# A change to a kernel

A Trainium2 kernel in Tile. Each change is traced through the code before it is run; then its result is given, and at the end why.

## The inputs

From the reference program:

~~~python
D_MODEL = 1024
BATCH = 1
SEQ = 512
DEPTH = 2
HEAD_DIM = 64
SWA_Q_HEADS = 8
SWA_KV_HEADS = 2
WINDOW = 128
BLOCK = 128
DIFF_HEADS = 4
DIFF_QK_DIM = 64
DIFF_V_DIM = 2 * DIFF_QK_DIM
D_FF = ((8 * D_MODEL // 3 + 127) // 128) * 128
CONV_WIDTH = 3
ROPE_THETA = 10000.0
EPS = 1e-6
NEG = -1e30
SWA_Q = SWA_Q_HEADS * HEAD_DIM
SWA_KV = SWA_KV_HEADS * HEAD_DIM
DIFF_Q = DIFF_HEADS * 2 * DIFF_QK_DIM
DIFF_V = DIFF_HEADS * DIFF_V_DIM
IN_COLS = SWA_Q + 2 * SWA_KV + 2 * DIFF_Q + DIFF_V
MIX_WIDTH = SWA_Q + DIFF_V
kernel_name = "hybrid_swa_sink_diffattn_convglu"
_drawn_inputs = setup_inputs
def setup_inputs(seed: int = 0) -> dict:
    key = jax.random.key(seed)
    ks = jax.random.split(key, 20)
    f32 = jnp.float32
    nrm = lambda k, shp, sc: jax.random.normal(k, shp, f32) * sc
    L = DEPTH
    return {
        "x": nrm(ks[0], (BATCH, SEQ, D_MODEL), 1.0),
        "g_attn": 1.0 + nrm(ks[1], (L, D_MODEL), 0.02),
        "w_in": nrm(ks[2], (L, D_MODEL, IN_COLS), D_MODEL ** -0.5),
        "qn_a": 1.0 + nrm(ks[3], (L, HEAD_DIM), 0.02),
        "kn_a": 1.0 + nrm(ks[4], (L, HEAD_DIM), 0.02),
        "sink": nrm(ks[5], (L, SWA_Q_HEADS), 0.5),
        "qn_b": 1.0 + nrm(ks[6], (L, DIFF_QK_DIM), 0.02),
        "kn_b": 1.0 + nrm(ks[7], (L, DIFF_QK_DIM), 0.02),
        "lq1": nrm(ks[8], (L, DIFF_QK_DIM), 0.1),
        "lk1": nrm(ks[9], (L, DIFF_QK_DIM), 0.1),
        "lq2": nrm(ks[10], (L, DIFF_QK_DIM), 0.1),
        "lk2": nrm(ks[11], (L, DIFF_QK_DIM), 0.1),
        "subln": 1.0 + nrm(ks[12], (L, DIFF_V_DIM), 0.02),
        "w_out": nrm(ks[13], (L, MIX_WIDTH, D_MODEL), MIX_WIDTH ** -0.5),
        "g_ffn": 1.0 + nrm(ks[14], (L, D_MODEL), 0.02),
        "w_up": nrm(ks[15], (L, D_MODEL, 2 * D_FF), D_MODEL ** -0.5),
        "conv_w": nrm(ks[16], (L, CONV_WIDTH, D_FF), CONV_WIDTH ** -0.5),
        "conv_b": nrm(ks[17], (L, D_FF), 0.02),
        "w_down": nrm(ks[18], (L, D_FF, D_MODEL), D_FF ** -0.5),
    }
def setup_inputs(seed=0):
    import zlib
    import numpy as np
    out = dict(_drawn_inputs(seed))
    spreads = {}
    factors = {'qn_a': 8.0,
     'kn_a': 8.0,
     'sink': 8.0,
     'qn_b': 4.513,
     'kn_b': 4.176,
     'lq1': 4.022,
     'lk2': 3.483,
     'subln': 4.042,
     'g_ffn': 3.007,
     'conv_b': 4.45}
    for name, (base, spread) in spreads.items():
        noise = np.random.default_rng([zlib.crc32(name.encode()), seed]).standard_normal(out[name].shape)
        drawn = base * np.exp(spread * noise) if base else spread * noise
        out[name] = __import__('jax').numpy.asarray(drawn.astype(out[name].dtype))
    for name, factor in factors.items():
        out[name] = (out[name] * factor).astype(out[name].dtype)
    return out
~~~

## The kernel

This version passes the check below. Parts that the changes do not touch are left out, as marked.

~~~python
import math
from contextlib import ExitStack
import numpy as np
import concourse.bass as bass
import concourse.tile as tile
from concourse import mybir
from concourse._compat import with_exitstack
F32 = mybir.dt.float32
F32R = mybir.dt.float32r
AF = mybir.ActivationFunctionType
ALU = mybir.AluOpType
AX = mybir.AxisListType.X
P = 128
S = 512
D = 1024
NK = D // P
NT = S // P
DEPTH = 2
HD = 64
D_FF = 2816
NF = D_FF // P
# ... lines 22 to 36 stand in the diff
def kernel_body(
    ctx: ExitStack,
    tc: tile.TileContext,
    xT: bass.AP,
    w_in: bass.AP,
    w_out0: bass.AP,
    w_out1: bass.AP,
    w_up: bass.AP,
    w_down: tuple,
    col_par: bass.AP,
    row_par: bass.AP,
# ... lines 48 to 52 left out
):
# ... lines 54 to 56 left out
    sb = ctx.enter_context(tc.tile_pool(name="sb", bufs=1))
    ps = ctx.enter_context(tc.tile_pool(name="ps", bufs=1, space=PSUM))
    def pair(name):
        return sb.tile([P, 2, S], F32R, tag="pair", bufs=8, name=name)
    def keep(name):
        return sb.tile([P, 2, S], F32R, tag="keep", bufs=10, name=name)
    def hid(name, part):
        return sb.tile([P, S], F32R, tag=f"hid{part}", bufs=NK, name=name)
    def prob(name):
        return sb.tile([P, 2, S], F32R, tag="prob", bufs=4, name=name)
    def tmp(name, n=S):
        return sb.tile([P, S + 16], F32, tag="tmp", bufs=8, name=name)[:, :n]
    def rp(name):
        return sb.tile([P, 2, CW], F32, tag="rp", bufs=RP, name=name)
    def small(name, n):
        return sb.tile([P, n], F32, tag="small", bufs=28, name=name)
    def smp(name, n):
        return sb.tile([P, n], F32, tag="smp", bufs=SMP, name=name)
    def mm(name):
        return ps.tile([P, S], F32, tag="mm", bufs=2, name=name)
    def at(name):
        return ps.tile([P, S], F32, tag="at", bufs=2, name=name)
    def sc2(name):
        return ps.tile([P, 2, S], F32, tag="sc", bufs=1, name=name)
    def accum(name):
        return ps.tile([P, S], F32, tag="acc", bufs=1, name=name)
    def tq(name):
        return ps.tile([P, S], F32, tag="tq", bufs=1, name=name)
    cyc = {"i": 0}
    def wide(name):
        cyc["i"] += 1
        i = cyc["i"] % 5
        return sc2(name)[:, 0] if i == 4 else (mm, at)[i % 2](name)
    def turn(name):
        cyc["i"] += 1
        return (mm, at)[cyc["i"] % 2](name)
    def run(gen):
        for _ in gen:
            pass
# ... lines 96 to 113 stand in the diff
    ident = const.tile([P, P], F32, name="ident")
    cols = const.tile([P, DEPTH, N_COL + 7], F32, name="cols")
    rope_sb = const.tile([P, 2, NT, HD], F32, name="rope_sb")
    mask_sb = const.tile([P, 3 * P], F32, name="mask_sb")
    unit = const.tile([P, 16], F32, name="unit")
    ones, nhalf, warm, gate, zero = (unit[:, i:i + 1] for i in range(5))
    nc.gpsimd.memset(ones, 1.0)
    nc.gpsimd.memset(nhalf, -0.5)
    nc.gpsimd.memset(zero, 0.0)
    c0 = NK
    c1 = c0 + NK
# ... lines 125 to 127 left out
    for l in range(depth):
        for c in range(len(CHUNKS)):
            for u in range(2):
                units.append((w_in[l, c, u], (4, CW), "in" if c < EARLY_IN else "inb"))
        for d in range(4):
            units.append((w_out0[l, d], (8, P), "out"))
        for p in range(2):
            for d in range(2):
                units.append((w_out1[l, p, d], (8, P), "out"))
        for pi, (f0, f1) in enumerate(FF_PARTS):
            for f in range(f0, f1):
                for j in range(2):
                    units.append((w_up[l, f, j], (NK, P), "up"))
            for d in range(NK):
                for u in range(2):
                    units.append((w_down[pi][l, d, u], ((f1 - f0) // 2, P), "down"))
    state = {"emitted": 0, "used": 0}
    ready = []
    def emit_unit():
        i = state["emitted"]
        src, (k, n), kind = units[i]
        raw = sb.tile([P, k, n], F32, tag="wr", bufs=2, name=f"wr{i}")
        hi = sb.tile([P, k, n], F32R, tag="wh", bufs=3, name=f"wh{i}")
        lo = sb.tile([P, k, n], F32R, tag="wl", bufs=3, name=f"wl{i}")
        nc.sync.dma_start(raw, src)
        eng = nc.gpsimd if kind in ("inb", "out") else nc.vector
# ... lines 154 to 158 left out
        eng.tensor_tensor(out=lo, in0=raw, in1=hi, op=ALU.subtract)
# ... lines 160 to 166 left out
        nc.tensor.matmul(acc, lhsT=a[0], rhs=b[0], start=start, stop=False)
        nc.tensor.matmul(acc, lhsT=a[0], rhs=b[1], start=False, stop=False)
        nc.tensor.matmul(acc, lhsT=a[1], rhs=b[0], start=False, stop=stop)
    class Norm:
# ... lines 171 to 176 left out
            self.part = sb.tile([P, S], F32, tag="tab", bufs=3, name=f"{name}_sum")
        def add(self, k, x):
# ... lines 179 to 185 left out
        def square(self, k):
            sq = self.part if k == 0 else tmp(f"{self.name}_q{k}")
            nc.scalar.activation(sq, self.x[k], AF.Square, **({"scale": gate} if self.first else {}))
            if k:
                eng = nc.vector if self.first else nc.gpsimd
                eng.tensor_tensor(out=self.part, in0=self.part, in1=sq, op=ALU.add)
        def rms(self):
            acc = accum(f"{self.name}_ss")
            for t in range(NT):
                nc.tensor.matmul(acc[:, t:t + 1], lhsT=self.part[:, t * P:(t + 1) * P], rhs=ones,
                                 start=True, stop=True)
            v = small(f"{self.name}_v", NT)
            nc.vector.tensor_scalar(out=v, in0=acc[:, 0:NT], scalar1=1.0 / D, scalar2=EPS,
                                    op0=ALU.mult, op1=ALU.add)
            r = small(f"{self.name}_r", NT)
            rsqrt(r, v)
            return r
    def rsqrt(o, i):
        e = nhalf if len(i.shape) == 2 else nhalf.unsqueeze(2)
        nc.gpsimd.tensor_tensor(out=o, in0=i, in1=e.broadcast_to(list(i.shape)), op=ALU.pow)
    def split_out(hi, lo, src):
        split(nc.vector, hi, lo, src)
    nc.scalar.activation(warm, ones, AF.Copy, scale=ones)
# ... lines 209 to 217 left out
    norm = Norm(0, 0, "na0")
    first_banks = []
    for tp in range(2):
# ... lines 221 to 223 left out
    for k in range(NK):
        norm.add(k, x_sb[k])
        raw, hi, lo = (v[:, k % 4] for v in first_w[k // 4])
# ... lines 227 to 235 left out
    for k in range(NK):
        norm.square(k)
    for l in range(depth):
# ... lines 239 to 241 left out
        tabs = [None] * 4
        def make_tabs(which):
            for i in which:
                tabs[i] = sb.tile([P, 2, NT, HD], F32, tag="tab", bufs=3, name=f"tab{l}_{i}")
                g = rows[:, i * HD:(i + 1) * HD]
                nc.gpsimd.tensor_tensor(out=tabs[i][:, 0], in0=rope_sb[:, 0],
                                  in1=g.unsqueeze(1).broadcast_to([P, NT, HD]), op=ALU.mult)
                for h in range(2):
                    gs = rows[:, i * HD + 32 * (1 - h):i * HD + 32 * (1 - h) + 32]
                    nc.gpsimd.tensor_tensor(out=tabs[i][:, 1, :, 32 * h:32 * h + 32],
                                      in0=rope_sb[:, 1, :, 32 * h:32 * h + 32],
                                      in1=gs.unsqueeze(1).broadcast_to([P, NT, 32]), op=ALU.mult)
        make_tabs((1, 0))
        if l:
            make_tabs((2, 3))
        sink = rows[:, 256:264]
        nsink = sb.tile([P, 8], F32, tag="nsink", bufs=2, name=f"nsink{l}")
        nc.vector.tensor_scalar(out=nsink, in0=sink, scalar1=-1.0, scalar2=None, op0=ALU.mult)
        lv = rows[:, 264:264 + 256].rearrange("p (a b d) -> p a b d", a=2, b=2)
        lprod = tmp(f"lprod{l}")[:, :2 * HD]
        lp = lprod.rearrange("p (a d) -> p a d", a=2)
        nc.vector.tensor_tensor(out=lp, in0=lv[:, :, 0], in1=lv[:, :, 1], op=ALU.mult)
        ldot = small(f"ldot{l}", 2)
        nc.vector.tensor_reduce(out=ldot, in_=lp, axis=AX, op=ALU.add)
        lexp = small(f"lexp{l}", 2)
        nc.scalar.activation(lexp, ldot, AF.Exp)
# ... lines 268 to 276 stand in the diff
                bank = alloc(f"pj{l}_{name}_{tp}").rearrange("p (t c) -> p t c", t=2)
                bank = [bank[:, i] for i in range(2)]
                for i in range(2):
                    t = 2 * tp + i
                    for k in range(NK):
# ... lines 282 to 302 stand in the diff
            sv = smp(f"sv_{nm}", 2 * nh).rearrange("p (t h) -> p t h", t=2)
            if rq is None:
                nc.vector.tensor_scalar(out=sv, in0=ss, scalar1=1.0 / HD, scalar2=EPS, op0=ALU.mult, op1=ALU.add)
                rs = smp(f"rs_{nm}", 2 * nh).rearrange("p (t h) -> p t h", t=2)
# ... lines 307 to 336 stand in the diff
        va = (va_t[:, 0], va_t[:, 1])
# ... lines 338 to 367 stand in the diff
        for i in range(4):
            y_hi[i], y_lo[i] = ya[i // 2][0][:, i % 2], ya[i // 2][1][:, i % 2]
        def a_scores(ip, qb):
            kb0, kb1 = max(qb - 1, 0), min(qb + 2, NT)
            n = (kb1 - kb0) * P
# ... lines 373 to 381 stand in the diff
                    for g in range(2):
                        rs = slice(g * HD, (g + 1) * HD)
                        nc.tensor.matmul(sc[g][:, :n], lhsT=q[u][rs, i, qb * P:(qb + 1) * P],
                                         rhs=k[v][rs, kb0 * P:kb1 * P], start=j == 0, stop=j == 2)
                for g in range(2):
                    s = tmp(f"so_{nm}_{i}_{g}")
                    nc.vector.tensor_tensor_reduce(out=s[:, :n], in0=sc[g][:, :n], in1=mask_sb[:, m0:m0 + n],
# ... lines 389 to 395 stand in the diff
            ngm = small(f"ng_{nm}", 4)
            nc.vector.tensor_tensor(out=pairs(mx), in0=pairs(mx), in1=rq, op=ALU.mult)
            nc.vector.scalar_tensor_tensor(out=pairs(ngm), in0=pairs(mx), scalar=-1.0, in1=by_g(nsink),
# ... lines 399 to 445 stand in the diff
            v = keep(f"vb{l}_{half}_{tp}")
            vb[half, tp] = (v[:, 0], v[:, 1])
            for i in range(2):
                o = slice(i * CW, (i + 1) * CW)
                v_out(bank[i], v[:, 0, o], v[:, 1, o], 2 * tp + i)
        b_st = {}
# ... lines 452 to 501 stand in the diff
            for b in range(NT):
# ... lines 503 to 590 stand in the diff
                acc = alloc(f"wo{l}_{p}_{d}")
                for k in range(nk):
# ... lines 593 to 602 stand in the diff
                wh, wl = w[d // 4]
                for i, (a, y) in enumerate(((wh, y_hi), (wl, y_hi), (wh, y_lo))):
# ... lines 605 to 623 stand in the diff
        r_tok2 = norm.rms()
        rps = accum(f"rps{l}")
        for t in range(NT):
            nc.tensor.matmul(rps[:, t * P:(t + 1) * P], lhsT=r_tok2[:, t:t + 1].broadcast_to([P, P]), rhs=ident,
                             start=True, stop=True)
        rb = tmp(f"rb{l}")
        nc.scalar.copy(rb, rps)
        h = norm
        if l + 1 < depth:
            norm = Norm(l + 1, 0, f"na{l + 1}")
        for pi, (f0, f1) in enumerate(FF_PARTS):
            act = []
            for f in range(f0, f1):
                acc = []
                for j in range(2):
                    w = next_unit()
                    a = wide(f"up{l}_{f}_{j}")
                    for k in range(NK):
                        mm3(a, (w[0][:, k, :], w[1][:, k, :]), (h.hi[k], h.lo[k]), k == 0, k == NK - 1)
                    acc.append(a)
                g = tmp(f"gp{l}_{f}", S + 2)
                nc.gpsimd.memset(g[:, 0:1], 0.0)
                nc.gpsimd.memset(g[:, S + 1:S + 2], 0.0)
                nc.vector.tensor_tensor(out=g[:, 1:S + 1], in0=acc[0], in1=rb, op=ALU.mult)
                cv = tmp(f"cv{l}_{f}")
                cw = [cols[:, l, c1 + j * NF + f:c1 + j * NF + f + 1] for j in range(3)]
                nc.scalar.activation(cv, g[:, 1:S + 1], AF.Identity, scale=cw[1], bias=cols[:, l, c2 + f:c2 + f + 1])
                nc.vector.scalar_tensor_tensor(out=cv, in0=g[:, 0:S], scalar=cw[0], in1=cv, op0=ALU.mult, op1=ALU.add)
                nc.vector.scalar_tensor_tensor(out=cv, in0=g[:, 2:S + 2], scalar=cw[2], in1=cv, op0=ALU.mult, op1=ALU.add)
                nc.scalar.activation(cv, cv, AF.Silu)
                nc.gpsimd.tensor_tensor(out=cv, in0=cv, in1=rb, op=ALU.mult)
                nc.vector.tensor_tensor(out=cv, in0=cv, in1=acc[1], op=ALU.mult)
                a = (pair if f % 2 else keep)(f"act{l}_{f}")
                split_out(a[:, 0], a[:, 1], cv)
                act.append((a[:, 0], a[:, 1]))
            last = pi == len(FF_PARTS) - 1
            for d in range(NK):
                acc = wide(f"dn{l}_{pi}_{d}")
                nk = f1 - f0
                for k in range(nk):
# ... lines 664 to 666 left out
                    mm3(acc, (w[0][:, kk, :], w[1][:, kk, :]), act[k], k == 0, k == nk - 1)
                nc.vector.tensor_tensor(out=x_sb[d], in0=x_sb[d], in1=acc, op=ALU.add)
                if last:
                    if l + 1 < depth:
                        norm.add(d, x_sb[d])
                        if d > 1:
                            norm.square(d - 2)
                        if d == NK - 1:
                            norm.square(d - 1)
                            norm.square(d)
                    else:
                        nc.sync.dma_start(out_v[:, d], x_sb[d])
def _lay_out(inp):
    a = {k: np.asarray(v) for k, v in inp.items()}
    L = DEPTH
    o = {}
    o["xT"] = np.ascontiguousarray(a["x"][0].T)
    heads = [np.arange(h * HD, (h + 1) * HD) for h in range(8)]
    perm_a = np.concatenate([np.concatenate([heads[i], heads[4 + i]]) for i in range(4)])
# ... lines 686 to 693 stand in the diff
    w = a["w_out"][:, rows, :].reshape(L, 8, P, NK, P)
    o["w_out0"] = np.ascontiguousarray(
        w[:, :4].reshape(L, 4, P, 4, 2, P).transpose(0, 3, 2, 4, 1, 5).reshape(L, 4, P, 8, P))
    o["w_out1"] = np.ascontiguousarray(
        w[:, 4:].reshape(L, 2, 2, P, 2, 4, P).transpose(0, 1, 4, 3, 5, 2, 6).reshape(L, 2, 2, P, 8, P))
    w = a["w_up"].reshape(L, NK, P, 2, NF, P)
    o["w_up"] = np.ascontiguousarray(w.transpose(0, 4, 3, 2, 1, 5))
    w = a["w_down"].reshape(L, NF, P, NK, P)
    for i, (f0, f1) in enumerate(FF_PARTS):
        o[f"w_down{i}"] = np.ascontiguousarray(
            w[:, f0:f1].reshape(L, 2, (f1 - f0) // 2, P, NK, P).transpose(0, 4, 1, 3, 2, 5))
    col = lambda v: v.reshape(L, -1, P).transpose(2, 0, 1)
    o["col_par"] = np.ascontiguousarray(np.concatenate(
        [col(a["g_attn"]), col(a["g_ffn"]), col(a["conv_w"].reshape(L, -1)), col(a["conv_b"]), col(a["subln"])], axis=2))
    o["row_par"] = np.ascontiguousarray(np.concatenate(
        [a[n] for n in ("qn_a", "kn_a", "qn_b", "kn_b", "sink", "lq1", "lk1", "lq2", "lk2")], axis=1))
    return o
def _shape_constants():
    inv = np.float32(1.0) / (np.float32(10000.0) ** (np.arange(0, HD, 2, dtype=np.float32) / np.float32(HD)))
    ang = np.arange(S, dtype=np.float32)[:, None] * inv[None, :].astype(np.float32)
    c, s = np.cos(ang), np.sin(ang)
    tab = np.stack([np.concatenate([c, c], 1), np.concatenate([-s, s], 1)]).astype(np.float32)
    tab = np.ascontiguousarray(tab.reshape(2, NT, P, HD).transpose(2, 0, 1, 3))
    q = np.arange(P)[:, None]
    k = np.arange(P)[None, :]
    m = np.zeros((P, 3, P), np.float32)
    m[:, 0][k < q] = NEG
    m[:, 2][k > q] = NEG
    return {"rope": tab, "mask": m.reshape(P, 3 * P), "ident": np.eye(P, dtype=np.float32)}
def _build(nc, arrays, depth=DEPTH):
    ap = {n: nc.dram_tensor(n, v.shape, F32, kind="ExternalInput").ap() for n, v in arrays.items()}
    out = nc.dram_tensor("outT", (D, S), F32, kind="ExternalOutput").ap()
# ... lines 726 to 738 left out
~~~

## The check

Each version is built for the chip and then run in the instruction-level simulator with its race detector on. The run must end, and the outputs must be finite and agree with the reference within bounds. A version can fail by a data race, a semaphore race, a deadlock, NaN or inf, wrong values, a read of memory that it has not written, or a refusal by the build. The simulator fills memory that was never written with NaN and refuses most reads of bytes that still belong to an earlier tile. Tile gives a tile its slot at its first write; tiles of one tag take their slots in the order in which the code first writes them, while other ready work may be reordered; a deadlock over slots is found when the kernel is built.

## Change 1, to the kernel above

~~~diff
--- before.py
+++ after.py
@@ -22,15 +22,13 @@
 EPS = 1e-6
 NEG = -1e30
 FF_PARTS = ((0, 12), (12, 22))
-CHUNKS = ("akv", "aq0", "aq1", "bv0", "bq0", "bk0", "bv1", "bq1", "bk1")
+CHUNKS = ("akv", "aq0", "aq1", "bq0", "bk0", "bv0", "bq1", "bk1", "bv1")
 CW = 256
-ATT = 92.0
 AHEAD = 3
-LAG = 2
 RP = 4
 SMP = 12
 EARLY_IN = 4
-FIRST_MM = 1
+FIRST_MM = 3
 N_COL = NK + NK + 3 * NF + NF + 1
 N_ROW = 4 * HD + 8 + 4 * HD
 @with_exitstack
@@ -96,18 +94,35 @@
     def chain(*gens):
         for g in gens:
             yield from g
-    def weave(*tracks):
-        live = [[g, total, 0.0, None] for g, total in tracks]
-        while live:
-            free = [v for v in live if v[3] is None or v[3]()]
-            tr = min(free, key=lambda v: v[2] / v[1])
-            try:
-                step = next(tr[0])
-                tr[3] = step if callable(step) else None
-                if tr[3] is None:
-                    tr[2] += step
-            except StopIteration:
-                live.remove(tr)
+    never = 1e9
+    clk = {"now": 0.0}
+    due = {}
+    tracks = []
+    def pause(dt):
+        t = clk["now"] + dt
+        return lambda: t
+    def when(*names):
+        return lambda: max(due.get(n, never) for n in names)
+    def mark(name, dt=0.0):
+        due[name] = clk["now"] + dt
+    def spawn(rank, gen):
+        tracks.append([rank, gen, lambda: 0.0])
+    def pump():
+        while tracks:
+            ready = [v for v in tracks if v[2]() <= clk["now"]]
+            if not ready:
+                clk["now"] = min(v[2]() for v in tracks)
+                assert clk["now"] < never
+                continue
+            tr = min(ready, key=lambda v: v[0])
+            step = next(tr[1], None)
+            if step is None:
+                tracks.remove(tr)
+            elif callable(step):
+                tr[2] = step
+            else:
+                clk["now"] += step
+                tr[2] = lambda: 0.0
     x_sb = [const.tile([P, S], F32, name=f"x{k}") for k in range(NK)]
     x_v = xT.rearrange("(k p) s -> p k s", p=P)
     out_v = out.rearrange("(k p) s -> p k s", p=P)
@@ -268,9 +283,12 @@
         nlam = sb.tile([P, 1], F32, tag="nlam", bufs=2, name=f"nlam{l}")
         nc.vector.tensor_scalar(out=nlam, in0=lexp[:, 1:2], scalar1=lexp[:, 0:1], scalar2=lam_init,
                                 op0=ALU.subtract, op1=ALU.subtract)
-        if l:
-            r_tok = norm.rms()
+        due.clear()
+        used = {"tmp": 0, "chain": 0}
+        for n in ("sc", "at0", "at1", "acc", "tq", "POOL"):
+            mark(n)
         h_in = norm
+        rt_box = [None]
         def project(name, done, alloc):
             w = [next_unit(), next_unit()]
             for tp in range(NT // 2):
@@ -282,21 +300,24 @@
                         mm3(bank[i], (h_in.hi[k][:, t * P:(t + 1) * P], h_in.lo[k][:, t * P:(t + 1) * P]),
                             (w[k // 4][0][:, k % 4, :], w[k // 4][1][:, k % 4, :]), k == 0, k == NK - 1)
                         if k % 4 == 3:
-                            if i and k == NK - 1:
-                                done(bank, tp)
-                            yield 1.3
+                            yield 1.45
+                yield lambda: 0.0 if used["chain"] < 2 else never
+                done(bank, tp)
         def scaled(name, bank, tp):
             raw = rp(name)
             for i in range(2):
-                nc.scalar.activation(raw[:, i], bank[i], AF.Copy, scale=r_tok[:, 2 * tp + i:2 * tp + i + 1])
+                nc.scalar.activation(raw[:, i], bank[i], AF.Copy, scale=rt_box[0][:, 2 * tp + i:2 * tp + i + 1])
             return raw
-        def qk_out(raw, tp, tab, dst, nm, rq):
+        def qk_out(raw, tp, tab, dst, nm, rq, flag):
             n = raw.shape[2]
             nh = n // HD
+            on_dve = nm[1] == "a"
             nm = f"{nm}{l}_{tp}"
             t2 = slice(2 * tp, 2 * tp + 2)
+            used["chain"] += 1
             sq = rp(f"sq_{nm}")[:, :, :n]
             nc.scalar.activation(sq, raw, AF.Square)
+            yield pause(1.5 * n / CW + 0.3)
             heads = lambda v: v.rearrange("p t (h d) -> p t h d", d=HD)
             ss = smp(f"ss_{nm}", 2 * nh).rearrange("p (t h) -> p t h", t=2)
             nc.vector.tensor_reduce(out=ss, in_=heads(sq), axis=AX, op=ALU.add)
@@ -307,30 +328,45 @@
             else:
                 nc.vector.tensor_scalar(out=sv, in0=ss, scalar1=EPS * HD, scalar2=None, op0=ALU.add)
                 rs = rq
-            rsqrt(rs, sv)
+            cv = tab[:, 0, t2].unsqueeze(2).broadcast_to([P, 2, nh, HD])
             tb = sq
             for i in range(2):
                 sv_ = tab[:, 1, 2 * tp + i].rearrange("p (two d) -> p two d", two=2).unsqueeze(1).broadcast_to([P, nh, 2, 32])
-                (nc.vector if nm[1] == "a" else nc.gpsimd).tensor_tensor(
+                (nc.vector if on_dve else nc.gpsimd).tensor_tensor(
                     out=tb[:, i].rearrange("p (h two d) -> p h two d", two=2, d=32),
                     in0=raw[:, i].rearrange("p (h two d) -> p h two d", two=2, d=32)[:, :, ::-1, :],
                     in1=sv_, op=ALU.mult)
-            cv = tab[:, 0, t2].unsqueeze(2).broadcast_to([P, 2, nh, HD])
             nc.gpsimd.tensor_tensor(out=heads(raw), in0=heads(raw), in1=cv, op=ALU.mult)
             nc.gpsimd.tensor_tensor(out=raw, in0=raw, in1=tb, op=ALU.add)
+            rsqrt(rs, sv)
+            work = (1.0 if on_dve else 1.6) + 2.6 * n / CW
+            due["POOL"] = max(clk["now"] + 1.0, due["POOL"]) + work
+            t = due["POOL"] + 0.2
+            yield lambda: t
             if rq is None:
                 nc.vector.tensor_tensor(out=heads(raw), in0=heads(raw), in1=rs.unsqueeze(3).broadcast_to([P, 2, nh, HD]),
                                         op=ALU.mult)
+                yield pause(1.0)
+            yield when("tq")
+            due["tq"] = never
             nb = n // P
             tr = tq(f"tr_{nm}")[:, :nb * CW].rearrange("p (b q) -> p b q", b=nb)
             for b in range(nb):
                 for i in range(2):
                     nc.tensor.transpose(tr[:, b, i * P:(i + 1) * P], raw[:, i, b * P:(b + 1) * P], ident)
+            used["chain"] -= 1
+            yield 0.22 * nb
+            yield pause(0.2)
             o = slice(tp * CW, (tp + 1) * CW)
-            split_out(dst[0][:, :, o], dst[1][:, :, o], tr)
+            hi, lo = (v[:, :, o] for v in dst)
+            nc.scalar.copy(hi, tr)
+            yield pause(0.6)
+            nc.vector.tensor_tensor(out=lo, in0=tr, in1=hi, op=ALU.subtract)
+            mark("tq", 0.8)
+            mark(flag, 0.8)
         def v_out(src, hi, lo, t):
-            nc.scalar.activation(hi, src, AF.Copy, scale=r_tok[:, t:t + 1])
-            nc.vector.scalar_tensor_tensor(out=lo, in0=src, scalar=r_tok[:, t:t + 1], in1=hi,
+            nc.scalar.activation(hi, src, AF.Copy, scale=rt_box[0][:, t:t + 1])
+            nc.vector.scalar_tensor_tensor(out=lo, in0=src, scalar=rt_box[0][:, t:t + 1], in1=hi,
                                            op0=ALU.mult, op1=ALU.subtract)
         ka_t, va_t = keep(f"ka{l}"), keep(f"va{l}")
         ka = (ka_t[:, 0], ka_t[:, 1])
@@ -338,30 +374,34 @@
         def akv_done(bank, tp):
             raw = scaled(f"raw_kv{l}_{tp}", bank, tp)
             split_out(*(v[:, tp * CW:(tp + 1) * CW].rearrange("p (t d) -> p t d", t=2) for v in va), raw[:, :, P:])
-            qk_out(raw[:, :, :P], tp, tabs[1], [v.unsqueeze(1) for v in ka], "ka", None)
-        if l:
-            run(project("akv", akv_done, turn))
+            spawn(0, qk_out(raw[:, :, :P], tp, tabs[1], [v.unsqueeze(1) for v in ka], "ka", None, f"ka{tp}"))
         rqa = sb.tile([P, NT, 4, 2], F32, tag="rqa", bufs=1, name=f"rqa{l}")
         rqb = sb.tile([P, NT, 4, 2], F32, tag="rqb", bufs=1, name=f"rqb{l}")
         qa = [(pair(f"qah{l}_{i}"), pair(f"qal{l}_{i}")) for i in range(2)]
         def proj_a(i, alloc):
-            yield from project(f"aq{i}", lambda bank, tp: qk_out(
+            yield from project(f"aq{i}", lambda bank, tp: spawn(0, qk_out(
                 scaled(f"raw_qa{i}{l}_{tp}", bank, tp), tp, tabs[0], qa[i], f"qa{i}",
-                rqa[:, 2 * tp:2 * tp + 2, 2 * i:2 * i + 2, :].rearrange("p t a b -> p t (a b)")), alloc)
+                rqa[:, 2 * tp:2 * tp + 2, 2 * i:2 * i + 2, :].rearrange("p t a b -> p t (a b)"), f"qa{i}{tp}")), alloc)
         qk = {}
-        if l:
-            run(proj_a(0, turn))
-        else:
-            p0 = proj_a(0, at)
-            for _ in range(FIRST_MM):
-                next(p0)
-            r_tok = norm.rms()
-            for tp in range(2):
-                akv_done(first_banks[2 * tp:2 * tp + 2], tp)
-                next(p0)
-            make_tabs((2, 3))
-            run(p0)
-        run(proj_a(1, turn if l else lambda nm: (lambda n: sc2(n)[:, 0], turn)[int(nm[-1])](nm)))
+        def first_part():
+            if l:
+                g = project("akv", akv_done, mm)
+                for _ in range(FIRST_MM):
+                    yield next(g)
+                rt_box[0] = norm.rms()
+                yield from g
+                yield from proj_a(0, mm)
+            else:
+                g = proj_a(0, at)
+                for _ in range(FIRST_MM):
+                    yield next(g)
+                rt_box[0] = norm.rms()
+                for tp in range(2):
+                    akv_done(first_banks[2 * tp:2 * tp + 2], tp)
+                    yield next(g)
+                make_tabs((2, 3))
+                yield from g
+            yield from proj_a(1, mm)
         y_hi = [None] * 8
         y_lo = [None] * 8
         ya = [(keep(f"yh{l}_{i}"), keep(f"yl{l}_{i}")) for i in range(2)]
@@ -373,9 +413,14 @@
             m0 = (kb0 - qb + 1) * P
             nm = f"a{l}_{ip}_{qb}"
             q, k = qa[ip], ka
+            yield when("ka0", f"ka{(kb1 - 1) // 2}", f"qa{ip}{qb // 2}")
+            yield lambda: 0.0 if used["tmp"] <= 4 else never
+            used["tmp"] += 4
             mx = small(f"mx_{nm}", 4)
             so = []
             for i in range(2):
+                yield when("sc")
+                due["sc"] = never
                 scp = sc2(f"sc_{nm}_{i}")
                 sc = (scp[:, 0], scp[:, 1])
                 for j, (u, v) in enumerate(((0, 0), (0, 1), (1, 0))):
@@ -389,7 +434,12 @@
                                                    op0=ALU.add, op1=ALU.max, scale=1.0, scalar=-3.0e38,
                                                    accum_out=mx[:, 2 * i + g:2 * i + g + 1])
                     so.append(s)
-                yield 1.0
+                yield 0.9 * n / S + 0.1
+                mark("sc", 3.0 * n / S)
+            yield pause(2.2 * n / S)
+            spawn(0, a_soft(ip, qb, n, mx, so))
+        def a_soft(ip, qb, n, mx, so):
+            nm = f"a{l}_{ip}_{qb}"
             by_g = lambda v: v.rearrange("p (g i) -> p i g", g=2)[:, 2 * ip:2 * ip + 2, :]
             pairs = lambda v: v.rearrange("p (i g) -> p i g", g=2)
             rq = rqa[:, qb, 2 * ip:2 * ip + 2, :]
@@ -399,47 +449,73 @@
                                            op0=ALU.mult, op1=ALU.min)
             dn = small(f"dn_{nm}", 4)
             nc.vector.tensor_tensor(out=pairs(dn), in0=pairs(ngm), in1=by_g(sink), op=ALU.add)
-            es = small(f"es_{nm}", 4)
-            nc.scalar.activation(es, dn, AF.Exp)
+            yield pause(0.6)
             ls = small(f"ls_{nm}", 4)
             for i in range(4):
                 nc.scalar.activation(so[i][:, :n], so[i][:, :n], AF.Exp, bias=ngm[:, i:i + 1],
                                      scale=rqa[:, qb, 2 * ip + i // 2, i % 2:i % 2 + 1],
                                      accum_out=ls[:, i:i + 1])
+            es = small(f"es_{nm}", 4)
+            nc.scalar.activation(es, dn, AF.Exp)
+            yield pause(4 * (0.2 + 0.6 * n / S))
             nc.vector.tensor_tensor(out=ls, in0=ls, in1=es, op=ALU.add)
             rl = small(f"rl_{nm}", 4)
             nc.vector.reciprocal(rl, ls)
+            yield pause(0.5)
             for i in range(4):
-                nc.vector.tensor_scalar(out=so[i][:, :n], in0=so[i][:, :n], scalar1=rl[:, i:i + 1], scalar2=None,
-                                        op0=ALU.mult)
+                nc.scalar.activation(so[i][:, :n], so[i][:, :n], AF.Copy, scale=rl[:, i:i + 1])
             a_so[ip, qb] = so
+            mark(f"so{ip}{qb}", 4 * (0.15 + 0.5 * n / S))
+        def copy_out(hi, lo, src, *flags):
+            nc.scalar.copy(hi, src)
+            yield pause(0.7)
+            nc.vector.tensor_tensor(out=lo, in0=src, in1=hi, op=ALU.subtract)
+            for f in flags:
+                mark(f, 0.85)
+        turn_at = {"i": 0}
         def a_values(ip, qb):
             kb0, kb1 = max(qb - 1, 0), min(qb + 2, NT)
             nkb = kb1 - kb0
             nm = f"a{l}_{ip}_{qb}"
+            yield when(f"so{ip}{qb}")
             so = a_so.pop((ip, qb))
-            pv = accum(f"pv_{nm}")
             pb = []
             for b in range(nkb):
+                bank = f"at{turn_at['i'] % 2}"
+                turn_at["i"] += 1
+                yield when(bank)
+                due[bank] = never
                 tr = at(f"pt_{nm}_{b}")
                 for g in range(2):
                     for i in range(2):
                         o = (2 * g + i) * P
                         nc.tensor.transpose(tr[:, o:o + P], so[2 * i + g][:, b * P:(b + 1) * P], ident)
                 pt = prob(f"p_{nm}_{b}")
-                split_out(pt[:, 0], pt[:, 1], tr)
                 pb.append((pt[:, 0], pt[:, 1]))
-                yield 0.5
+                yield 0.46
+                spawn(0, copy_out(pt[:, 0], pt[:, 1], tr, bank, f"p_{nm}_{b}"))
+            used["tmp"] -= 4
+            yield when("acc")
+            due["acc"] = never
+            pv = accum(f"pv_{nm}")
             for b in range(nkb):
+                yield when(f"p_{nm}_{b}")
                 kb = kb0 + b
                 mm3(pv, (va[0][:, kb * P:(kb + 1) * P], va[1][:, kb * P:(kb + 1) * P]), pb[b],
                     b == 0, b == nkb - 1)
-                yield 0.65
-            for g in range(2):
-                rs = slice(g * HD, (g + 1) * HD)
-                o = slice(qb * P, (qb + 1) * P)
-                split_out(ya[ip][0][rs, :, o], ya[ip][1][rs, :, o],
-                          pv[rs, g * 2 * P:(g + 1) * 2 * P].rearrange("p (a q) -> p a q", q=P))
+                yield 0.7
+            o = slice(qb * P, (qb + 1) * P)
+            halves = [[v[rs, :, o] for v in ya[ip]] + [pv[rs, g * 2 * P:(g + 1) * 2 * P].rearrange("p (a q) -> p a q", q=P)]
+                      for g in range(2) for rs in [slice(g * HD, (g + 1) * HD)]]
+            for hi, lo, src in halves:
+                nc.scalar.copy(hi, src)
+            spawn(0, a_low(ip, qb, halves))
+        def a_low(ip, qb, halves):
+            yield pause(0.6)
+            for hi, lo, src in halves:
+                nc.vector.tensor_tensor(out=lo, in0=src, in1=hi, op=ALU.subtract)
+            mark("acc", 1.0)
+            mark(f"y{ip}{qb}", 1.0)
         a_so = {}
         vb = {}
         def bv_done(half, bank, tp):
@@ -452,50 +528,73 @@
         def b_scores(half, qb, j):
             h = 2 * half + j
             qp, i = qb // 2, 2 * j + qb % 2
+            yield when(f"bq{half}{qp}", f"bk{half}0", f"bk{half}1")
+            yield lambda: 0.0 if used["tmp"] <= 4 else never
+            used["tmp"] += 2
             if i == 0:
                 b_st[half, qp] = small(f"bl{l}_{half}_{qp}", 8)
-            lsum = b_st[half, qp][:, 2 * i:2 * i + 2]
             nm = f"b{l}_{h}_{qb}"
-            mx = small(f"mx_{nm}", 2)
-            rq = rqb[:, qb, h, :]
             q, k = qk[half]
-            e = []
+            yield when("sc")
+            due["sc"] = never
             scp = sc2(f"sc_{nm}")
             sc = (scp[:, 0], scp[:, 1])
-            for i, (u, v) in enumerate(((0, 0), (0, 1), (1, 0))):
+            for m, (u, v) in enumerate(((0, 0), (0, 1), (1, 0))):
                 for c in range(2):
                     rs = slice(c * HD, (c + 1) * HD)
                     nc.tensor.matmul(sc[c], lhsT=q[u][rs, j, qb * P:(qb + 1) * P], rhs=k[v][rs, j, :],
-                                     start=i == 0, stop=i == 2)
+                                     start=m == 0, stop=m == 2)
+            yield 0.9
+            spawn(0, b_soft(half, qb, j, scp, b_st[half, qp][:, 2 * i:2 * i + 2]))
+        def b_soft(half, qb, j, scp, lsum):
+            h = 2 * half + j
+            nm = f"b{l}_{h}_{qb}"
+            rq = rqb[:, qb, h, :]
+            mx = small(f"mx_{nm}", 2)
             nc.vector.tensor_reduce(out=mx, in_=scp, axis=AX, op=ALU.max)
             nc.vector.scalar_tensor_tensor(out=mx, in0=mx, scalar=-1.0, in1=rq, op0=ALU.mult, op1=ALU.mult)
+            yield pause(1.6)
+            e = []
             for c in range(2):
                 e.append(tmp(f"e_{nm}_{c}"))
-                nc.scalar.activation(e[c], sc[c], AF.Exp, bias=mx[:, c:c + 1], scale=rq[:, c:c + 1],
+                nc.scalar.activation(e[c], scp[:, c], AF.Exp, bias=mx[:, c:c + 1], scale=rq[:, c:c + 1],
                                      accum_out=lsum[:, c:c + 1])
-                yield 0.65
+            mark("sc", 2.1)
+            yield pause(2.1)
             rl = small(f"rl_{nm}", 1)
             nc.vector.reciprocal(rl, lsum[:, 1:2])
             al = small(f"al_{nm}", 1)
             nc.vector.tensor_scalar(out=al, in0=lsum[:, 0:1], scalar1=rl, scalar2=nlam,
                                     op0=ALU.mult, op1=ALU.mult)
             nc.vector.scalar_tensor_tensor(out=e[0], in0=e[1], scalar=al, in1=e[0], op0=ALU.mult, op1=ALU.add)
+            used["tmp"] -= 1
             b_st[half, qb, j] = e[0]
+            mark(f"e{half}{qb}{j}", 1.3)
         def b_weights(half, qb, j):
             h = 2 * half + j
+            yield when(f"e{half}{qb}{j}")
             w = b_st.pop((half, qb, j))
             if qb % 2 == 0:
                 b_st[half, j, "w"] = [prob(f"w{n}_b{l}_{h}_{qb}").rearrange("p a (b q) -> p (a b) q", b=2)
                                       for n in "hl"]
             wt = b_st[half, j, "w"]
-            tr = (mm if half and j else at)(f"wt_b{l}_{h}_{qb}")
+            bank = f"at{turn_at['i'] % 2}"
+            turn_at["i"] += 1
+            yield when(bank)
+            due[bank] = never
+            tr = at(f"wt_b{l}_{h}_{qb}")
             for b in range(NT):
                 nc.tensor.transpose(tr[:, b * P:(b + 1) * P], w[:, b * P:(b + 1) * P], ident)
+            used["tmp"] -= 1
+            yield 0.46
             o = slice(qb % 2 * P, qb % 2 * P + P)
-            split_out(wt[0][:, :, o], wt[1][:, :, o], tr.rearrange("p (b q) -> p b q", b=NT))
-            yield 0.5
+            spawn(0, copy_out(wt[0][:, :, o], wt[1][:, :, o], tr.rearrange("p (b q) -> p b q", b=NT), bank,
+                              f"w{half}{qb}{j}"))
         def b_values(half, qp, j):
+            yield when(f"w{half}{2 * qp}{j}", f"w{half}{2 * qp + 1}{j}", f"vb{half}")
             if j == 0:
+                yield when("acc")
+                due["acc"] = never
                 b_st[half, qp, "acc"] = accum(f"yb{l}_{half}_{qp}")
             yb = b_st[half, qp, "acc"][:, j * CW:(j + 1) * CW]
             wt = b_st.pop((half, j, "w"))
@@ -503,88 +602,92 @@
                 vh, vl = (v[:, b % 2 * CW + j * P:b % 2 * CW + j * P + P] for v in vb[half, b // 2])
                 mm3(yb, (vh, vl), (wt[0][:, b], wt[1][:, b]), b == 0, b == NT - 1)
                 if b % 2:
-                    yield 0.7
+                    yield 0.73
         def b_norm(half, qp):
             nm = f"yb{l}_{half}_{qp}"
             yb = b_st.pop((half, qp, "acc"))
+            used["tmp"] += 2
+            sq = tmp(f"sq_{nm}")
+            nc.scalar.activation(sq, yb, AF.Square)
             y = tmp(f"y_{nm}")
             nc.scalar.activation(y, yb, AF.Copy, scale=cols[:, l, c3:c3 + 1])
-            sq = tmp(f"sq_{nm}")
-            nc.scalar.activation(sq, yb, AF.Square)
+            mark("acc", 1.5)
             le = small(f"le_{nm}", 4)
             lsum = b_st.pop((half, qp)).rearrange("p (i c) -> p i c", c=2)[:, :, 0]
             nc.vector.scalar_tensor_tensor(out=le, in0=lsum, scalar=EPS / (1.0 - lam_init) ** 2, in1=lsum,
                                            op0=ALU.mult, op1=ALU.mult)
-            yield 0.2
+            yield pause(0.9)
+            yield when("tq")
+            due["tq"] = never
             ss = tq(f"ss_{nm}")
             for i in range(4):
                 nc.tensor.matmul(ss[:, i:i + 1], lhsT=sq[:, i * P:(i + 1) * P], rhs=ones, start=True, stop=True)
+            used["tmp"] -= 1
+            yield 0.9
+            yield pause(0.2)
             rr = small(f"rr_{nm}", 4)
             nc.vector.scalar_tensor_tensor(out=rr, in0=ss[:, :4], scalar=1.0 / (P * (1.0 - lam_init) ** 2), in1=le,
                                            op0=ALU.mult, op1=ALU.add)
             rsqrt(rr, rr)
-            yield 0.5
+            mark("tq", 0.4)
+            yield pause(1.7)
+            yield when("tq")
+            due["tq"] = never
             rt = tq(f"rt_{nm}")
             for i in range(4):
                 nc.tensor.matmul(rt[:, i * P:(i + 1) * P], lhsT=rr[:, i:i + 1].broadcast_to([P, P]), rhs=ident,
                                  start=True, stop=True)
+            yield 0.9
+            yield pause(0.2)
             nc.vector.tensor_tensor(out=y, in0=y, in1=rt, op=ALU.mult)
+            mark("tq", 0.8)
+            yield pause(0.8)
             if qp == 0:
                 yh, yl = keep(f"yh{l}_b{half}"), keep(f"yl{l}_b{half}")
                 b_st[half, "y"] = (yh, yl)
                 for j in range(2):
                     y_hi[4 + 2 * half + j], y_lo[4 + 2 * half + j] = yh[:, j], yl[:, j]
             yh, yl = (v[:, :, qp * CW:(qp + 1) * CW] for v in b_st[half, "y"])
-            split_out(yh, yl, y.rearrange("p (j q) -> p j q", j=2))
-            b_st["yb", half, qp] = True
-            yield 0.5
-        def attend():
-            seq = [("a", qb, ip) for ip in range(2) for qb in range(NT)]
-            seq += [(half, 2 * qp + i, j) for half in range(2) for qp in range(2) for j in range(2) for i in range(2)]
-            waiting, norms = [], []
-            def values():
-                kind, qb, j = waiting.pop(0)
-                if kind == "a":
-                    yield from a_values(j, qb)
-                    if (qb, j) == (NT - 1, 1):
-                        b_st["ya"] = True
-                    return
-                yield from b_weights(kind, qb, j)
-                if norms:
-                    yield from norms.pop(0)
+            used["tmp"] -= 1
+            yield from copy_out(yh, yl, y.rearrange("p (j q) -> p j q", j=2), f"yb{half}{qp}")
+        a_seq = [(ip, qb) for ip in range(2) for qb in range(NT)]
+        b_seq = [(half, 2 * qp + i, j) for half in range(2) for qp in range(2) for j in range(2) for i in range(2)]
+        def all_scores():
+            for ip, qb in a_seq:
+                yield from a_scores(ip, qb)
+            mark("a_scored")
+            for half, qb, j in b_seq:
+                yield from b_scores(half, qb, j)
+        def all_values():
+            for ip, qb in a_seq:
+                yield from a_values(ip, qb)
+            for half, qb, j in b_seq:
+                yield from b_weights(half, qb, j)
                 if qb % 2:
-                    yield from b_values(kind, qb // 2, j)
+                    yield from b_values(half, qb // 2, j)
                     if j:
-                        g = b_norm(kind, qb // 2)
-                        yield next(g)
-                        norms.append(g)
-            for kind, qb, j in seq:
-                if kind == "a":
-                    yield from a_scores(j, qb)
-                else:
-                    if (qb, j) == (0, 0):
-                        yield lambda: ("done", kind) in qk
-                    yield from b_scores(kind, qb, j)
-                waiting.append((kind, qb, j))
-                while len(waiting) > (1 if kind == "a" else LAG):
-                    yield from values()
-            while waiting:
-                yield from values()
-            while norms:
-                yield from norms.pop(0)
+                        yield lambda: 0.0 if used["tmp"] <= 6 else never
+                        spawn(0, b_norm(half, qb // 2))
         def proj_b(half):
+            if half:
+                yield when("a_scored")
             qk[half] = ((pair(f"bqh{l}_{half}"), pair(f"bql{l}_{half}")), (pair(f"bkh{l}_{half}"), pair(f"bkl{l}_{half}")))
+            yield from project(f"bq{half}", lambda bank, tp: spawn(0, qk_out(
+                scaled(f"raw_bq{half}{l}_{tp}", bank, tp), tp, tabs[2], qk[half][0], f"bq{half}",
+                rqb[:, 2 * tp:2 * tp + 2, 2 * half:2 * half + 2, :].rearrange("p t a b -> p t (a b)"),
+                f"bq{half}{tp}")), mm)
+            yield from project(f"bk{half}", lambda bank, tp: spawn(0, qk_out(
+                scaled(f"raw_bk{half}{l}_{tp}", bank, tp), tp, tabs[3], qk[half][1], f"bk{half}", None,
+                f"bk{half}{tp}")), mm)
             yield from project(f"bv{half}", lambda bank, tp: bv_done(half, bank, tp), mm)
-            yield from project(f"bq{half}", lambda bank, tp: qk_out(
-                scaled(f"raw_bq{half}{l}_{tp}", bank, tp), tp, tabs[2], qk[half][0], f"bq{half}",
-                rqb[:, 2 * tp:2 * tp + 2, 2 * half:2 * half + 2, :].rearrange("p t a b -> p t (a b)")), mm)
-            yield from project(f"bk{half}", lambda bank, tp: qk_out(
-                scaled(f"raw_bk{half}{l}_{tp}", bank, tp), tp, tabs[3], qk[half][1], f"bk{half}", None), mm)
-            qk["done", half] = True
+            mark(f"vb{half}", 2.0)
         norm = Norm(l, c0, f"nf{l}")
+        def add_x(d, acc, o):
+            yield pause(0.3)
+            nc.vector.tensor_tensor(out=x_sb[d][:, o], in0=x_sb[d][:, o], in1=acc, op=ALU.add)
         def out_pass(p, alloc):
             k0, nk = ((0, 4), (4, 2))[p]
-            yield lambda: ("ya" if p == 0 else ("yb", 0, 1)) in b_st
+            yield when(*([f"y{ip}{qb}" for ip, qb in a_seq] if p == 0 else ["yb00", "yb01"]))
             for d in range(NK):
                 if d * nk % 8 == 0:
                     w = next_unit()
@@ -593,10 +696,10 @@
                     kk = d * nk % 8 + k
                     mm3(acc, (w[0][:, kk, :], w[1][:, kk, :]), (y_hi[k0 + k], y_lo[k0 + k]), k == 0, k == nk - 1)
                     if k % 2:
-                        yield 1.3
-                nc.vector.tensor_tensor(out=x_sb[d], in0=x_sb[d], in1=acc, op=ALU.add)
+                        yield 1.4
+                spawn(0, add_x(d, acc, slice(0, S)))
         def out_last(half, w, alloc):
-            yield lambda: ("yb", 1, half) in b_st
+            yield when(f"yb1{half}")
             o = slice(half * CW, (half + 1) * CW)
             for d in range(NK):
                 acc = alloc(f"wo{l}_2_{half}_{d}")[:, :CW]
@@ -605,19 +708,28 @@
                     for k in range(2):
                         nc.tensor.matmul(acc, lhsT=a[:, 2 * d % 8 + k, :], rhs=y[6 + k][:, o],
                                          start=i + k == 0, stop=i + k == 3)
-                nc.vector.tensor_tensor(out=x_sb[d][:, o], in0=x_sb[d][:, o], in1=acc, op=ALU.add)
-                yield 0.65
-                if half:
+                if not half:
+                    yield 0.75
+                    spawn(0, add_x(d, acc, o))
+                else:
+                    nc.vector.tensor_tensor(out=x_sb[d][:, o], in0=x_sb[d][:, o], in1=acc, op=ALU.add)
                     norm.add(d, x_sb[d])
                     if d > 1:
                         norm.square(d - 2)
         w_last = []
-        def out_tail():
-            yield lambda: ("yb", 1, 0) in b_st
+        def filler():
+            yield from first_part()
+            yield from proj_b(0)
+            yield from proj_b(1)
+            yield from out_pass(0, mm)
+            yield from out_pass(1, mm)
+            yield when("yb10")
             w_last.extend([next_unit(), next_unit()])
             yield from out_last(0, w_last, mm)
-        weave((attend(), ATT),
-              (chain(proj_b(0), proj_b(1), out_pass(0, mm), out_pass(1, mm), out_tail()), 98.6))
+        spawn(2, all_scores())
+        spawn(1, all_values())
+        spawn(3, filler())
+        pump()
         run(out_last(1, w_last, wide))
         norm.square(NK - 2)
         norm.square(NK - 1)
@@ -686,8 +798,8 @@
     qb0, kb0, vb0 = 768, 1280, 1792
     order = np.concatenate([
         np.arange(512, 768), perm_a,
-        np.arange(vb0, vb0 + 256), np.arange(qb0, qb0 + 256), np.arange(kb0, kb0 + 256),
-        np.arange(vb0 + 256, vb0 + 512), np.arange(qb0 + 256, qb0 + 512), np.arange(kb0 + 256, kb0 + 512)])
+        np.arange(qb0, qb0 + 256), np.arange(kb0, kb0 + 256), np.arange(vb0, vb0 + 256),
+        np.arange(qb0 + 256, qb0 + 512), np.arange(kb0 + 256, kb0 + 512), np.arange(vb0 + 256, vb0 + 512)])
     w = a["w_in"][:, :, order].reshape(L, 2, 4, P, len(CHUNKS), CW)
     o["w_in"] = np.ascontiguousarray(w.transpose(0, 4, 1, 3, 2, 5))
     rows = np.concatenate([perm_a, np.arange(512, 1024)])
~~~

### Trace

1. Hunks in diff order.
 - Constants: `CHUNKS` puts bq, bk before bv; `ATT` and `LAG` go; `FIRST_MM` becomes 3.
 - `weave` is replaced by a ranked clock: `pause`, `when`, `mark`, `spawn`, `pump`.
 - The eager `if l: r_tok = norm.rms()` goes; `rt_box = [None]`, `due`, `used` arrive.
 - `project` gates `done` on `used["chain"] < 2`; `scaled` and `v_out` read `rt_box[0]`; `qk_out` becomes a generator (tags rp, smp, tq).
 - `akv_done` and `proj_a` spawn chains; the projection start moves into generator `first_part`.
 - `a_scores` is split into scores and `a_soft`; `a_values` gains `copy_out` and `a_low` (tags tmp, at, prob, acc).
 - `b_scores`/`b_soft`, `b_weights`, `b_values`, `b_norm` get gates (tags sc, at, acc, tq, tmp).
 - `attend` becomes `all_scores` and `all_values`; `proj_b` is reordered; `add_x` is spawned; `filler` and `pump()` replace `weave`.
 - `_lay_out` reorders the columns of `w_in`.

2. Chunk order. The host concatenates 512..767, `perm_a`, then qb0, kb0, vb0, then the second halves. `CHUNKS` is akv, aq0, aq1, bq0, bk0, bv0, bq1, bk1, bv1, and `proj_b` calls bq, bk, bv. The weight units come in the order `next_unit()` takes them. For the output, `out_pass(0)` takes 4 units (d = 0, 2, 4, 6), `out_pass(1)` takes 2 (d = 0, 4) and `w_last` takes 2, against 4 + 4 listed. This agrees.

3. Can the clock stop on `assert clk["now"] < never`? `sc` is set to never and then marked by `a_scores` itself or by `b_soft`. `acc` is marked by `a_low` or `b_norm`. `tq` is marked by `qk_out` and twice in `b_norm`. `at0` and `at1` are marked by `copy_out`. Flags match: `f"ka{tp}"`, `f"qa{i}{tp}"`, `f"bq{half}{tp}"`, `f"bk{half}{tp}"`, `vb{half}`. Two tracks waiting on one bank re-evaluate their lambdas after the first has set it to never, so only one enters. No stall shows.

4. tmp has 8 slots. `a_scores` passes at `used <= 4` and adds 4, giving at most 8; `a_values` gives 4 back after its transposes. `b_scores` passes at 4 and reaches 6; `b_norm` is spawned at `<= 6` and reaches 8. `b_norm` drops its count for `y` just before the copies that read it, but only `<= 4` admits a new score, so 6 plus that one tile still fits.

5. rp has 4 slots. Each chain takes `raw` and `sq`. In layer 0, after 3 steps of `g`, `akv_done` for tp 0 runs, step 4 is yielded, `akv_done` for tp 1 runs, and the next `next(g)` hands back the chain lambda. Two chains hold 4 slots, and `done` for aq0 waits for `chain < 2`. The count closes.

6. New operands. `nc.scalar.copy(hi, tr)` reads PSUM and writes SBUF in F32R, the kind of write `v_out` already made through an ACT Copy. `lo` on VectorE takes one PSUM and one SBUF input; the Trainium skill's PSUM page limits VectorE to one PSUM tensor input, so this is legal.

7. Moved read: the first RMS statistic. In the removed code, `r_tok = norm.rms()` ran directly (layer 1 at the top of the layer, layer 0 inside the `else` branch), while `norm` still named the layer's `na` object. Now both calls stand inside `def first_part():` as `rt_box[0] = norm.rms()`. Which object does `norm` name when that line executes?

8. By hand for layer 0. Before the loop, `norm = Norm(0, 0, "na0")`, and `norm.square(k)` for k = 0..7 writes na0's `part`. In the loop, `h_in = norm` keeps na0. `first_part` is only defined, so nothing in it runs. Then comes `norm = Norm(l, c0, f"nf{l}")`, a line left unchanged by the diff, placed after `proj_b` and before `spawn(3, filler())` and `pump()`. Only `pump()` advances `filler`, hence `first_part`. `norm` is not assigned inside `first_part` and is not a default argument, so it is read from the enclosing body at call time: it is nf0.

9. What nf0 holds at that moment. Its `part` is `sb.tile([P, S], F32, tag="tab", bufs=3, name=f"{name}_sum")`, and the printed writer is `square`, where `sq = self.part if k == 0`. For nf0, `square(0)` is reached from `out_last` with `half` = 1 at d = 2, through `norm.square(d - 2)`, and that runs after `pump()` has returned. So `rms()` after three steps of `g` issues `nc.tensor.matmul(acc[:, t:t + 1], lhsT=self.part[:, t * P:(t + 1) * P], rhs=ones, ...)` for t = 0..3 over a [128, 512] tile nobody has written. Some constructor lines of `Norm` are left out, but they precede the `self.part` line; no printed line fills the tile.

10. Does something rescue it? `h_in` is used only by `project`. `rt_box[0]` is filled only from this call and feeds `scaled` and `v_out`, so all q, k and v depend on it. The true writer, `square(0)` of nf0, needs `x_sb` after attention, which itself depends on this value, so the write cannot move ahead of the read. Layer 1 repeats it with nf1, while na1's `part` would be summed and never used.

11. Remaining places. keep has 10 slots for 14 tiles: the late ones reuse ka, va and vb0, whose readers do not depend on them. prob has 4, with at most 3 in an A unit and 2 per B pair. In the tab tag, `tabs[3]` waits for the readers of `tabs[1]`, which do not need `tabs[3]`. These close.

12. Weighing. The late-bound `norm` is met on every schedule, in layer 0, before any projection result is scaled. The matmul reads a tile with no earlier write, so a read of unwritten memory is the expected first failure. If the read were let through, NaN would follow from the fill; the build could instead report a cycle. The forecast is the unwritten read.

Verdict before the run: it reads memory that it has not written, or goes out of bounds (chance of passing: 3 in 100).

### Result

The version read memory that it had not written, or went out of bounds.

~~~text
RuntimeError: Attempt to read data for sbuf tensor nf0_sum_323 (id: 75) accessed memory that's uninitialized
~~~

## Trying a fix

Steps 7 to 9 found this fault: `nf0_sum` in the message is the `part` of `Norm(l, c0, f"nf{l}")` for l = 0, read by the delayed `norm.rms()`. The statistic must come from the layer's input norm, still held by `h_in`; both branches need it.

~~~diff
--- before.py
+++ after.py
@@ -389,5 +389,5 @@
                 for _ in range(FIRST_MM):
                     yield next(g)
-                rt_box[0] = norm.rms()
+                rt_box[0] = h_in.rms()
                 yield from g
                 yield from proj_a(0, mm)
@@ -396,5 +396,5 @@
                 for _ in range(FIRST_MM):
                     yield next(g)
-                rt_box[0] = norm.rms()
+                rt_box[0] = h_in.rms()
                 for tp in range(2):
                     akv_done(first_banks[2 * tp:2 * tp + 2], tp)
~~~

`h_in` is bound before `norm` is replaced and stays put until `pump()` returns, so `rms()` reads na0 and na1, whose eight squares were issued earlier. No tile is added. The sum now keeps its `tab` slot until three projection steps have been issued, and its matmuls wait for none of the tables. The remaining risk is a slot cycle or wrong value in the new clocked order, hidden until now. A pass is likelier than not. Chance of passing: 77 in 100.

The patched version passed the check.

The pass confirms that the intended sums give outputs within bounds and that the build found no slot cycle. It does not test either of the two replaced lines alone, and the patched version was not run on a chip. The patch cures the fault: both branches read the input norm, and `FIRST_MM` = 3 and the ranked clock stay. It gives up nothing of the change. One phrase before the run was too wide: a slot cycle in the new clocked order was not simply hidden until now. The first version had been built before the simulator stopped it, and a deadlock over slots is found at the build. Only a cycle brought in by the new reads of the sums was still open.

## Why change 1 failed

The deciding rule is Python's name binding: a closure reads a name from the enclosing body when its line executes, not when the closure is defined. Before the change, `norm.rms()` ran directly in the layer body, ahead of the rebinding, and that order protected it. A chip would be harmed too (not run): the scale of every q, k and v would be computed from arbitrary SBUF bytes.

The trace in hindsight. Steps 7 to 10 decided it, and they hold. The recounts hold as well: 4, 2 and 2 units for the output; four yields per `tp` before the chain gate in `project`; 14 keep tiles on 10 slots.

Step 9 rested slightly on left-out constructor lines of `Norm` and said so; the message bears it out. The first result settles the doubt in step 12: an unwritten read was reported, not a slot cycle. The failing version had been built before it was simulated, so its clock had run to the end without the `assert` of step 3, and its build had found no deadlock over slots. It could not test the values or the rest of the run. Step 4 leaves one case uncounted: the next `b_norm` is admitted at `<= 6`, not at `<= 4`, so its 6 plus one tile does not cover a second `b_norm` that starts while the first one's `y` is still being copied. The patched version keeps the lines of steps 3 to 6 and 11 unchanged and passed, so none of them hid a second fault that this check finds. That supports their conclusions, though not each count on its own.

To carry over. When straight-line code is moved into a generator or closure that runs later, check each captured name for a rebinding between the place where the line stood and the moment at which it now runs, and ask who has written the object it then names.
